# The tail of the feed-forward down projection: split order, PSUM banks and waits of the last sixteen tiles

A Trainium2 kernel in raw Bass, reviewed for correctness before it was run.

## The reference

~~~python
import jax, jax.numpy as jnp
from jax import lax
import numpy as np
D_MODEL = 1024
BATCH = 1
SEQ = 1024
DEPTH = 1
N_META = 16
D_MIX = D_MODEL
LRU_WIDTH = D_MIX // 2
LRU_HEADS = 8
LRU_HEAD_DIM = LRU_WIDTH // LRU_HEADS
LRU_CONV = 4
LRU_C = 8.0
MLA_HEADS = 8
QK_NOPE = 64
QK_ROPE = 32
QK_DIM = QK_NOPE + QK_ROPE
V_DIM = (D_MIX - LRU_WIDTH) // MLA_HEADS
Q_LORA = 256
KV_LORA = 128
ROPE_THETA = 10000.0
Q_BLOCK = 128
D_FF = 2816
FFN_CONV = 3
EPS = 1e-6
NEG_INF = -1e30
IN_COLS = 2 * LRU_WIDTH + Q_LORA + KV_LORA + QK_ROPE
kernel_name = "hymba_rglru_mla_convglu_encoder"
def rmsnorm(x, g):
    xf = x.astype(jnp.float32)
    y = xf * lax.rsqrt(jnp.mean(xf * xf, axis=-1, keepdims=True) + EPS)
    return (y * g.astype(jnp.float32)).astype(x.dtype)
def dwconv(x, w, b, left):
    K = w.shape[0]
    T = x.shape[1]
    xp = jnp.pad(x, ((0, 0), (left, K - 1 - left), (0, 0)))
    y = xp[:, 0:T] * w[0]
    for k in range(1, K):
        y = y + xp[:, k:k + T] * w[k]
    return y + b
def rope(x, pos):
    R = x.shape[-1]
    inv_freq = ROPE_THETA ** (-jnp.arange(0, R, 2, dtype=jnp.float32) / R)
    ang = pos[:, None] * inv_freq[None, :]
    cos = jnp.cos(ang)[:, None, :]
    sin = jnp.sin(ang)[:, None, :]
    xf = x.astype(jnp.float32)
    x1, x2 = xf[..., :R // 2], xf[..., R // 2:]
    out = jnp.concatenate([x1 * cos - x2 * sin, x1 * sin + x2 * cos], axis=-1)
    return out.astype(x.dtype)
def _lin_combine(left, right):
    a1, b1 = left
    a2, b2 = right
    return a1 * a2, a2 * b1 + b2
def rg_lru_bidir(xc, w_a, b_a, w_x, b_x, lam):
    B, T, W = xc.shape
    xf = xc.astype(jnp.float32)
    xh = xf.reshape(B, T, LRU_HEADS, LRU_HEAD_DIM)
    r = jax.nn.sigmoid(jnp.einsum('bthi,nhij->nbthj', xh, w_a.astype(jnp.float32)).reshape(2, B, T, W)
                       + b_a.astype(jnp.float32)[:, None, None, :])
    i = jax.nn.sigmoid(jnp.einsum('bthi,nhij->nbthj', xh, w_x.astype(jnp.float32)).reshape(2, B, T, W)
                       + b_x.astype(jnp.float32)[:, None, None, :])
    log_a = -LRU_C * r * jax.nn.softplus(-lam.astype(jnp.float32))[:, None, None, :]
    a = jnp.exp(log_a)
    u = jnp.sqrt(-jnp.expm1(2.0 * log_a)) * (i * xf[None])
    _, h_fwd = lax.associative_scan(_lin_combine, (a[0], u[0]), axis=1)
    _, h_bwd = lax.associative_scan(_lin_combine, (a[1], u[1]), axis=1, reverse=True)
    return (h_fwd + h_bwd).astype(xc.dtype)
def block_attention(q, k, v):
    B, T, H, Dk = q.shape
    n_blocks = -(-T // Q_BLOCK)
    T_pad = n_blocks * Q_BLOCK
    pad = ((0, 0), (0, T_pad - T), (0, 0), (0, 0))
    q, k, v = jnp.pad(q, pad), jnp.pad(k, pad), jnp.pad(v, pad)
    key_valid = jnp.arange(T_pad) < T
    scale = 1.0 / np.sqrt(Dk).astype(np.float32)
    qb = q.reshape(B, n_blocks, Q_BLOCK, H, Dk).transpose(1, 0, 2, 3, 4)
    def one_block(qblk):
        s = jnp.einsum('bqhd,bkhd->bhqk', qblk, k).astype(jnp.float32) * scale
        s = jnp.where(key_valid[None, None, None, :], s, NEG_INF)
        p = jax.nn.softmax(s, axis=-1).astype(v.dtype)
        return jnp.einsum('bhqk,bkhd->bqhd', p, v)
    o = lax.map(one_block, qb)
    o = o.transpose(1, 0, 2, 3, 4).reshape(B, T_pad, H, v.shape[-1])
    return o[:, :T]
def setup_inputs(seed: int = 0) -> dict:
    key = jax.random.key(seed)
    ks = jax.random.split(key, 32)
    f32 = jnp.float32
    def nrm(k, shape, fan_in):
        return jax.random.normal(k, shape, f32) * (fan_in ** -0.5)
    def gain(k, shape):
        return 1.0 + 0.02 * jax.random.normal(k, shape, f32)
    L = DEPTH
    a0 = jax.random.uniform(ks[10], (L, 2, LRU_WIDTH), f32, 0.9, 0.999)
    return {
        "x": jax.random.normal(ks[0], (BATCH, SEQ, D_MODEL), f32),
        "meta_tokens": jax.random.normal(ks[1], (N_META, D_MODEL), f32),
        "norm_mix_g": gain(ks[2], (L, D_MODEL)),
        "w_in": nrm(ks[3], (L, D_MODEL, IN_COLS), D_MODEL),
        "conv_lru_w": nrm(ks[4], (L, LRU_CONV, LRU_WIDTH), LRU_CONV),
        "conv_lru_b": 0.01 * jax.random.normal(ks[5], (L, LRU_WIDTH), f32),
        "lru_w_a": nrm(ks[6], (L, 2, LRU_HEADS, LRU_HEAD_DIM, LRU_HEAD_DIM), LRU_HEAD_DIM),
        "lru_b_a": 0.1 * jax.random.normal(ks[7], (L, 2, LRU_WIDTH), f32),
        "lru_w_x": nrm(ks[8], (L, 2, LRU_HEADS, LRU_HEAD_DIM, LRU_HEAD_DIM), LRU_HEAD_DIM),
        "lru_b_x": 0.1 * jax.random.normal(ks[9], (L, 2, LRU_WIDTH), f32),
        "lru_lambda": jnp.log(a0) - jnp.log1p(-a0),
        "lru_gate_g": gain(ks[11], (L, LRU_WIDTH)),
        "q_latent_g": gain(ks[12], (L, Q_LORA)),
        "w_uq": nrm(ks[13], (L, Q_LORA, MLA_HEADS * QK_DIM), Q_LORA),
        "kv_latent_g": gain(ks[14], (L, KV_LORA)),
        "w_ukv": nrm(ks[15], (L, KV_LORA, MLA_HEADS * (QK_NOPE + V_DIM)), KV_LORA),
        "q_norm_g": gain(ks[16], (L, QK_DIM)),
        "k_norm_g": gain(ks[17], (L, QK_DIM)),
        "mla_out_g": gain(ks[18], (L, MLA_HEADS * V_DIM)),
        "w_out": nrm(ks[19], (L, D_MIX, D_MODEL), D_MIX),
        "norm_ffn_g": gain(ks[20], (L, D_MODEL)),
        "w_ffn_up": nrm(ks[21], (L, D_MODEL, 2 * D_FF), D_MODEL),
        "conv_ffn_w": nrm(ks[22], (L, FFN_CONV, D_FF), FFN_CONV),
        "conv_ffn_b": 0.01 * jax.random.normal(ks[23], (L, D_FF), f32),
        "w_ffn_down": nrm(ks[24], (L, D_FF, D_MODEL), D_FF),
    }
def reference(x, meta_tokens, norm_mix_g, w_in, conv_lru_w, conv_lru_b, lru_w_a, lru_b_a,
              lru_w_x, lru_b_x, lru_lambda, lru_gate_g, q_latent_g, w_uq, kv_latent_g, w_ukv,
              q_norm_g, k_norm_g, mla_out_g, w_out, norm_ffn_g, w_ffn_up, conv_ffn_w,
              conv_ffn_b, w_ffn_down):
    B = x.shape[0]
    meta = jnp.broadcast_to(meta_tokens.astype(x.dtype)[None], (B, N_META, D_MODEL))
    h = jnp.concatenate([meta, x], axis=1)
    T = h.shape[1]
    pos = jnp.arange(T, dtype=jnp.float32)
    splits = np.cumsum([LRU_WIDTH, LRU_WIDTH, Q_LORA, KV_LORA]).tolist()
    for l in range(DEPTH):
        hn = rmsnorm(h, norm_mix_g[l])
        proj = hn @ w_in[l]
        x_lru, g_lru, c_q, c_kv, k_pe = jnp.split(proj, splits, axis=-1)
        xc = dwconv(x_lru, conv_lru_w[l], conv_lru_b[l], left=LRU_CONV // 2)
        y_lru = rg_lru_bidir(xc, lru_w_a[l], lru_b_a[l], lru_w_x[l], lru_b_x[l], lru_lambda[l])
        y_lru = y_lru * jax.nn.gelu(g_lru)
        q = (rmsnorm(c_q, q_latent_g[l]) @ w_uq[l]).reshape(B, T, MLA_HEADS, QK_DIM)
        kv = (rmsnorm(c_kv, kv_latent_g[l]) @ w_ukv[l]).reshape(B, T, MLA_HEADS, QK_NOPE + V_DIM)
        k_nope, v = kv[..., :QK_NOPE], kv[..., QK_NOPE:]
        k_rope = jnp.broadcast_to(k_pe[:, :, None, :], (B, T, MLA_HEADS, QK_ROPE))
        k = jnp.concatenate([k_nope, k_rope], axis=-1)
        q = rmsnorm(q, q_norm_g[l])
        k = rmsnorm(k, k_norm_g[l])
        q = jnp.concatenate([q[..., :QK_NOPE], rope(q[..., QK_NOPE:], pos)], axis=-1)
        k = jnp.concatenate([k[..., :QK_NOPE], rope(k[..., QK_NOPE:], pos)], axis=-1)
        y_mla = block_attention(q, k, v).reshape(B, T, MLA_HEADS * V_DIM)
        y = jnp.concatenate([rmsnorm(y_lru, lru_gate_g[l]), rmsnorm(y_mla, mla_out_g[l])], axis=-1)
        h = h + y @ w_out[l]
        hn = rmsnorm(h, norm_ffn_g[l])
        gate, up = jnp.split(hn @ w_ffn_up[l], 2, axis=-1)
        gate = dwconv(gate, conv_ffn_w[l], conv_ffn_b[l], left=FFN_CONV // 2)
        h = h + (jax.nn.silu(gate) * up) @ w_ffn_down[l]
    return h[:, N_META:]
_drawn_inputs = setup_inputs
def setup_inputs(seed=0):
    import zlib
    import numpy as np
    out = dict(_drawn_inputs(seed))
    spreads = {}
    factors = {'lru_b_a': 4.846,
     'lru_b_x': 3.138,
     'lru_gate_g': 5.191,
     'q_latent_g': 5.53,
     'kv_latent_g': 3.043,
     'q_norm_g': 5.045,
     'k_norm_g': 5.48,
     'mla_out_g': 5.512,
     'norm_ffn_g': 5.176,
     'conv_ffn_b': 8.0}
    for name, (base, spread) in spreads.items():
        noise = np.random.default_rng([zlib.crc32(name.encode()), seed]).standard_normal(out[name].shape)
        drawn = base * np.exp(spread * noise) if base else spread * noise
        out[name] = __import__('jax').numpy.asarray(drawn.astype(out[name].dtype))
    for name, factor in factors.items():
        out[name] = (out[name] * factor).astype(out[name].dtype)
    return out
~~~

## The kernel before

This version passed the check below.

Parts that the change does not touch are left out, as marked.

~~~python
from contextlib import ExitStack
import numpy as np
import concourse.bass as bass
from concourse import mybir
F32 = mybir.dt.float32
F32R = mybir.dt.float32r
ACT = mybir.ActivationFunctionType
ALU = mybir.AluOpType
AX = mybir.AxisListType
P = 128
D = 1024
KD = D // P
META = 16
SEQ = 1024
T = META + SEQ
XT = SEQ // P
NT = XT + 1
LRU = 512
LF = LRU // P
TAPS = 4
LRU_C = 8.0
HEADS = 8
NOPE, ROPE = 64, 32
QK = NOPE + ROPE
VD = 64
QL, KVL = 256, 128
FF = 2816
NFF = FF // P
EPS = 1e-6
CH = [(0, 348), (348, 346), (694, 346)]
WORD = 4
def token_rows(i):
    return (P, META + P * i) if i < XT else (META, 0)
COLS = {}
# ... lines 35 to 39 left out
NCOL = _at
class Place:
    BASE = 1152
# ... lines 43 to 55 left out
def chain(eng, sem):
# ... lines 57 to 61 left out
    return link
def split_products(nc, out, w_h, w_l, x_h, x_l, first, last):
    nc.tensor.matmul(out, w_h, x_h, start=first, stop=False)
    nc.tensor.matmul(out, w_h, x_l, start=False, stop=False)
    return nc.tensor.matmul(out, w_l, x_h, start=False, stop=last)
M_SMALL = 0
M_YL = 1400
M_A = M_YL + LF * T
WORDS = 57048
VW = 2 * VD + 2
M_V = M_A
M_QK = M_V + NT * HEADS * VW
# ... lines 74 to 86 left out
M_XN = M_A
M_WR = M_XN + 2 * KD * T
M_GW = M_2
M_XPAD = M_GW + 8 * P
M_XC0 = M_XPAD + 1048
M_XCS = M_XC0 + T
M_XC1 = M_XCS + 2 * T
M_LRU = M_XC1 + T
M_GEL = M_LRU + 6 * T
M_C = M_GEL + T
M_CSQ = M_C + 6 * T
M_KPE = M_CSQ + 3 * T
NQ, NKV = HEADS * QK, HEADS * (NOPE + VD)
M_UQ = M_GW
M_UKV = M_UQ + 4 * NQ
assert M_WR + 6 * KD * P <= M_2 and M_UKV + 2 * NKV <= M_XC1 and M_KPE + T <= WORDS
def front_phase(nc, place, con, yl, qk, v, bank, dram, sem):
# ... lines 104 to 113 left out
    A, X, W = ([place(f"lru_{name}{d}", M_LRU + T * (3 * d + i), (T,)) for d in range(2)]
# ... lines 115 to 145 left out
    ST = 48
    def col(name, i):
        return par[:, COLS[name] + i:COLS[name] + i + 1]
    LOAD_CH = [(0, META + 2 * P)] + [(META + 2 * P * c, 2 * P) for c in range(1, XT // 2)]
# ... lines 150 to 175 left out
    def wait_read(eng, u):
        if u in act_reads:
            eng.wait_ge(sem["read_act"], act_reads.index(u) + 1)
        else:
            eng.wait_ge(sem["read_dve"], dve_reads.index(u) + 1)
    def last_user(b, n):
        return next((units[m] for m in range(n - 1, -1, -1) if bank_no[m] == b), None)
    LOADS = [(META, 0)] + [(P, META + P * i) for i in range(XT)]
    NL = len(LOADS)
# ... lines 185 to 194 left out
    PARTS = [(P, slice(0, XT)), (META, slice(XT, NT))]
# ... lines 196 to 258 left out
    def gpsimd(pool):
# ... lines 260 to 275 left out
        for n, ts in PARTS:
            x, c, s = kpe[0:n, ts], cg[0:n, ts, 1], sg[0:n, ts, 1]
            nc.gpsimd.tensor_tensor(kr[0:n, ts], x, c, ALU.mult).then_inc(sem["kpe_rope"], 1)
            nc.gpsimd.tensor_tensor(kx[0:n, ts, 0:half], x[:, :, half:], s[:, :, 0:half], ALU.mult)\
              .then_inc(sem["kpe_rope"], 1)
# ... lines 281 to 283 left out
        for n, ts in PARTS:
            nc.gpsimd.tensor_tensor(kr[0:n, ts], kr[0:n, ts], kx[0:n, ts], ALU.add).then_inc(sem["kpe_rope"], 1)
        pool.wait_ge(sem["kpe_rope"], 8)
        wait_tile(pool, ("g", LF - 1))
# ... lines 288 to 299 left out
    def scalar(act):
# ... lines 301 to 438 left out
        for n, ts in PARTS:
            nc.scalar.activation(psq[0:n, ts], st_ps[0:n, ts, 16:16 + ROPE], ACT.Square).then_inc(sem["pe_sq"], 1)
        for n, ts in PARTS:
            nc.scalar.activation(kpe[0:n, ts], st_ps[0:n, ts, 16:16 + ROPE], ACT.Copy).then_inc(sem["kpe_tm"], 1)
        act.wait_ge(sem["uq_in"], 16)
        nc.scalar.activation(uq_h, uq_raw, ACT.Copy).then_inc(sem["uq_hi"], 1)
# ... lines 445 to 449 left out
        for n, ts in PARTS:
            nc.scalar.activation(r_kv[0:n, ts], r_kv[0:n, ts], ACT.Sqrt).then_inc(sem["kv_std"], 1)
        def head_std(i):
            st = stat[0:rows(i), i % 2]
# ... lines 454 to 473 left out
    def vector(dve):
# ... lines 475 to 523 left out
        def low_c(k, c):
            c0, cn = chunk(("c", k, c))
            g = col("q_g", k) if k < 2 else col("kv_g", 0)
            dve.wait_ge(sem["c_hi"], c_units.index(("c", k, c)) + 1)
            nc.vector.scalar_tensor_tensor(out=c_l[:, k, c0:c0 + cn], in0=ps(("c", k, c))[:, 0:cn], scalar=g,
                                           in1=f32(c_h[:, k, c0:c0 + cn]), op0=ALU.mult, op1=ALU.subtract)\
# ... lines 530 to 642 left out
        for n, ts in PARTS:
            nc.vector.reciprocal(r_kv[0:n, ts], r_kv[0:n, ts]).then_inc(sem["kv_rstd"], 1)
        dve.wait_ge(sem["tables"], 3)
        dve.wait_ge(sem["read_dve"], len(dve_reads))
        def rope_parts(i):
            n, b = rows(i), i % 2
# ... lines 649 to 803 left out
M_YM = M_2
M_ATT = M_YM + (KD // 2) * (SEQ + 2)
SLOTS = NT
STACK = 80
PAIRS = XT // 2
NB = 7
PC = NB * (KD // 2) * P
M_XH = M_YL
M_H = M_XH + PAIRS * PC
M_R1 = M_H + XT * D
M_XL = M_YM + (KD // 2) * (SEQ + 2) - 2 * PC
M_R2 = M_XL + PAIRS * PC
M_WO = M_R1
assert M_H >= M_QK and M_WO + KD * (D // 2) <= M_2 and M_R1 <= M_XL
BLOCKS = ("b11", "b21", "b22", "t1", "t3", "t2", "t4")
# ... lines 819 to 824 left out
def attention_out_phase(nc, place, con, qk, v, yl, ym, res_t, x_h, x_l, up_raw, s_h, s_l, halo, bank, dram, sem):
# ... lines 826 to 839 left out
    NX = 2 * HEADS
# ... lines 841 to 846 left out
    M_Z = at
    assert M_Z % 8 == 0
    SCALE = float(np.float32(1.0) / np.sqrt(np.float32(QK)))
# ... lines 850 to 855 left out
    PREPARE = {0: ("tq0", "", "", "tq1"), 1: ("", "tk0", "", ""), 2: ("tk1", "", "a0", "a1"), 3: ("a2", "a3", "a4", "tm"),
               4: ("a5", "x0", "a6", "a7"), 5: ("a8", "x1", "a9", "a10"), 6: ("a11", "x2", "a12", "a13"),
               7: ("a14", "a15", "am", "r"), 8: ("", "", "", "")}
    FIRST = dict(PREPARE)
    FIRST.update({4: ("a5", "", "a6", "a7"), 5: ("a8", "", "a9", "a10"), 6: ("a11", "", "a12", "a13"), 8: ("x0", "x1", "x2", "")})
    META_QUERIES = {5: ("xt", "", "", ""), 7: ("", "", "", "xo")}
    LRU_SUMS = {1: ("ys", "", "", "")}
    END = HEADS - 1
    NONE = ("", "", "", "")
# ... lines 865 to 877 left out
    BY_ACT = {"r", "x0", "x1", "x2"}
    HIGH = {"tq0": 1, "tq1": 1, "tk0": 1, "tk1": 1, "tm": 2, "xt": 1, "xo": 1}
# ... lines 880 to 907 left out
    G = HEADS * SLOTS
# ... lines 909 to 965 left out
    ORDER = [("L", j) for j in range(XT)] + [("X", 0)] + [("T", t) for t in range(XT)]
    GROUPS = [("M", 0), ("M", 1), ("A", 0), ("B", 0), ("A", 1), ("B", 1)]
# ... lines 968 to 974 left out
    Y_ALL = y_count("T", XT - 1)
    ALL = XT + 1 + len(GROUPS)
# ... lines 977 to 991 left out
    L_SLOT = {3: 0, 4: 1, 6: 2, 7: 3}
# ... lines 993 to 1010 left out
    NBLK = PAIRS * NB
# ... lines 1012 to 1511 left out
    def tensor(pe):
        def tile_of(i):
            return slice(P * i, P * i + P) if i < XT else slice(SEQ, T)
        def job(j):
# ... lines 1516 to 1539 left out
            elif kind[0] == "a":
                pe.wait_ge(sem["side_hi"], hi_upto(j))
                c, t = divmod(int(kind[1:]), XT)
                ins = nc.tensor.matmul(side, q_h[b][0:QK, tile_of(t)], k_h[b][0:QK, 512 * c:512 * c + 512],
                                       start=True, stop=True)
            elif kind == "ys":
                pe.wait_ge(sem["ysum"], 3)
                ins = sums_y(0, side)
            elif kind == "r":
                wait_read(pe, ("am", h))
                ins = nc.tensor.transpose(side[0:XT, 0:P], mx_all, ident)
            elif kind in ("x0", "x1", "x2"):
                c = int(kind[1])
                w = 512 if c < 2 else META
# ... lines 1554 to 1558 left out
                ins = nc.tensor.matmul(side[0:2, 0:w], q_h[b][0:QK, qs], k_l[b][:, ks], start=False, stop=True)
            elif kind == "xt":
                pe.wait_ge(sem["x_prob"], 1)
                for t in range(NT):
                    n = rows(t)
                    ins = nc.tensor.transpose(side[0:n, NX * t:NX * t + NX], x_row[:, P * t:P * t + n],
                                              ident[0:NX, 0:NX])
            elif kind == "xo":
                ins = meta_pv(HEADS - 1)
            ins.then_inc(sem["side_done"], 1)
# ... lines 1569 to 1583 left out
        def lru_products(j, k):
            if k == 0:
                pe.wait_ge(sem["y_lo"], y_count("L", j))
                if j == 0:
                    wait_read(pe, ("r", END))
                elif j == 2:
                    wait_read(pe, ("xt", END))
                elif j == 5:
                    wait_read(pe, ("xo", END))
                else:
# ... lines 1594 to 1596 left out
            yh, y_lo = split_of("L", j)
            ins = split_products(nc, lru_bank(j), yh[:, k, :], y_lo[:, k, :], *wo(0, k), k == 0, k == LF - 1)
            if k == LF - 1:
                ins.then_inc(sem["wo_mm"], 1)
        def place_job(h, s, js, i):
            if js[i]:
                job(js[i])
            elif h == END and s in (6, 7):
                meta_pv(4 * (s - 6) + i)
            if h == END and s in L_SLOT:
# ... lines 1607 to 1661 left out
        for k in range(LF):
            ins = split_products(nc, bank(4)[0:2], ymeta_h[:, k, :], ymeta_l[:, k, :], *wo(0, k), k == 0, k == LF - 1)
        ins.then_inc(sem["wo_mm"], 1)
        for q, (kind, t) in enumerate(GROUPS):
# ... lines 1666 to 1673 left out
            for k in range(LF):
                if t == 0:
                    pe.wait_ge(sem["wo_lo"], KD * c + LF * w + k + 1)
                ins = split_products(nc, bank(q % 4)[0:n], yh[:, LF * w + k, 0:n], y_lo[:, LF * w + k, 0:n],
                                     *wo(c, LF * w + k), k == 0, k == LF - 1)
                if k == LF - 1:
# ... lines 1680 to 1692 left out
def ffn_phase(nc, place, con, hn_m, wo_all, h, x_h, x_l, up_raw, s_h, s_l, halo, bank, dram, out, sem):
    HALF_D = D // 2
# ... lines 1695 to 1714 left out
    staged = [place(f"staged{b}", M_H + 2 * D * (2 + b), (4, HALF_D)) for b in range(2)]
    b11, t1, t2, b21 = (BLOCKS.index(n) for n in ("b11", "t1", "t2", "b21"))
    over_h, over_l = (place(n, o, (PAIRS, NB, HALF_D)) for n, o in (("last_sums_h", M_XH), ("last_sums_l", M_XL)))
    last_sum = {"21": over_h[:, :, b11], "11": over_l[:, :, b11], "22": over_h[:, :, t1], "12": h[:, 0:4, HALF_D:D]}
    last_b = [x[:, :, t2] for x in (x_h, x_l)]
    last_a = [x[:, :, b21] for x in (x_h, x_l)]
    summed = {q: dram["down_sums"][n] for n, q in enumerate(("11", "21", "22"))}
    gs = [place("gate0", M_R1, (SEQ + 4,)), place("gate1", at, (SEQ + 4,))]; at += SEQ + 8
# ... lines 1723 to 1730 left out
    HALF = SEQ // 2
    GROUPS = NFF // 2
    ND = 4 * 7
    raw = [up_raw[:, b].rearrange("p (k n) -> p k n", k=4) for b in range(4)]
    A11, A12, A21, A22 = range(4)
    PRODUCTS = [(0, "b11", 0, True), (1, "t1", 2, True), (2, "t2", 0, False), (3, "b21", 3, True), (0, "t3", 0, False),
                (3, "b22", 2, False), (2, "t4", 0, False)]
    N_A11, N_S1, N_A12, N_S2, N_S3, N_A22, N_S4 = range(1, 8)
    NEEDS = [N_A11, N_S1, N_S2, N_S2, N_S3, N_S4, N_S4]
    P1, P5, P6, P2, P7, P3, P4 = range(1, 8)
    SUM_S1, SUM_S3, SUM_S2, SUM_S4 = range(1, 5)
    R1, R5, R2, R21 = range(1, 5)
    E11, E22, E12, E21 = range(1, 5)
    PLACES = {"11": (0, 0), "22": (1, 1), "12": (0, 1), "21": (1, 0)}
    A_ORDER = ("11", "22", "12", "21")
# ... lines 1746 to 1751 left out
    def acc(j, a):
        b = PRODUCTS[j][2]
        return bank(a if b == 0 else b)
    def part(x, q, o=0):
        m, c = PLACES[q]
# ... lines 1757 to 1765 left out
    def act_reads(g, a, n):
        return 7 * g + 4 * a + n
    def dve_reads(g, a, n):
        return 6 * g + 3 * a + n
    SUM_A3, SUM_B3, SUM_A2, SUM_A1, SUM_B2, SUM_A4, SUM_B1, SUM_B4 = range(1, 9)
    ADDED_BY_DVE = {1: 0, 6: 4}
    STAGED = {0: 0, 2: 1, 3: 2, 4: 3, 5: 4}
    STAGE_OF = {0: 0, 2: 1, 3: 0, 4: 1, 5: 0}
    USE_OF = {0: 0, 2: 0, 3: 1, 4: 1, 5: 2}
    QUARTER = {0: "11", 2: "22", 3: "21", 4: "11", 5: "22"}
    SLOT = (0, 1, 2, 0, 1, 2, 1)
    FRESH = (0, 4, 5)
    LAST = GROUPS - 1
    LAST_TILES = [(q, i) for q in ("21", "11", "12", "22") for i in range(4)]
    def down_sums(g, n):
        return 8 * g + n
    def down_splits(g, k, b=1):
        return 14 * g + 2 * k + 1 + b
    def down_done(g, k, i=3):
        return ND * g + 4 * k + i + 1
    def down_added(g, k, i=3):
        return 4 + 8 * g + ADDED_BY_DVE[k] + i + 1
    def down_staged(g, k, p=1):
        return 10 * g + 2 * STAGED[k] + p + 1
    def stage_uses(g, k):
        b = STAGE_OF[k]
        return (3, 2)[b] * g + USE_OF[k]
    def last_read(n):
        return down_added(LAST - 1, 6) + n + 1
    def a_of(k):
        return (part(av, "11"), s2_a, part(av, "12"), part(av, "22"), part(av, "21"), part(av, "11"), s2_a)[k]
    def b_block(e, c):
        return b_raw[e][:, HALF_D * c:HALF_D * c + HALF_D]
    def b_of(k):
        return (b_block(0, 0), b_block(0, 0), b_block(0, 1), b_block(0, 0), b_block(1, 0), b_block(0, 1), b_block(1, 1))[k]
    def ready(eng, name, value):
        if not isinstance(value, int) or value > 0:
            eng.wait_ge(sem[name], value)
    def over_groups(eng, first, steady, last):
        first(0)
        with eng.Fori(1, GROUPS - 1) as g:
            steady(g)
        last(GROUPS - 1)
    def sync(sp):
        def load(n, b):
            sp.dma_start(up_raw[:, b], dram["w_up"][bass.ds(n, 1), b].rearrange("o p n -> p (o n)"))\
              .then_inc(sem["up_in"][b], 16)
        def load_unit(g, a):
            pg, pa = (g, 0) if a else (g - 1, 1)
            if isinstance(g, int):
                sp.wait_ge(sem["halo_sum"], 8)
            ready(sp, "up_lo", splits(pg, pa, N_S2))
            ready(sp, "up_sum", sums(pg, pa, SUM_S4))
            load(2 * g + a, A11)
            ready(sp, "up_lo", splits(pg, pa, N_S3))
# ... lines 1821 to 1825 left out
        def load_down(g):
            ready(sp, "dn_lo", 14 * g)
            for e in range(2):
                sp.dma_start(b_raw[e], dram["w_down"].rearrange("(t p) n -> t p n", p=P)[bass.ds(2 * g + e, 1)]
# ... lines 1830 to 1840 left out
        def load_sum(n, q, k, last_use):
            sp.wait_ge(sem["pr_mm"], products(LAST, 1, last_use))
            sp.wait_ge(sem["added"][STAGE_OF[k]], 16 * (stage_uses(LAST - 1, k) + 1))
            sp.wait_ge(sem["stored"], 16 * (3 + n))
            sp.dma_start(last_sum[q], summed[q].rearrange("p (i n) -> p i n", i=4)).then_inc(sem["stored"], 16)
# ... lines 1846 to 1849 left out
        for n, (q, i) in enumerate(LAST_TILES):
            r, c = P * (i + (4 if q[0] == "2" else 0)), HALF_D if q[1] == "2" else 0
            sp.wait_ge(sem["dn_read"], last_read(n))
            sp.dma_start(out[r:r + P, c:c + HALF_D], last_sum[q][:, i]).then_inc(sem["stored"], 16)
        sp.wait_ge(sem["stored"], 16 * (6 + 4 * 4))
    def gpsimd(pool):
# ... lines 1856 to 1873 left out
        def add_staged(g, k):
# ... lines 1875 to 1880 left out
            nc.gpsimd.dma_start(summed[QUARTER[k]], staged[b].rearrange("p i n -> p (i n)"), accum_op=ALU.add)\
              .then_inc(sem["added"][b], 16)
        for g in range(LAST):
            for k in STAGED:
                add_staged(g, k)
# ... lines 1886 to 1889 left out
    def scalar(act):
# ... lines 1891 to 1926 left out
        def high_a(g, k):
            if k == 0:
                act.wait_ge(sem["prod"], 4 * g + 1)
            if k == 1:
                ready(act, "dn_mm", down_done(g - 1, 6))
            if k >= 3:
                act.wait_ge(sem["dn_mm"], down_done(g, {3: 0, 4: 1, 5: 2, 6: 4}[k]))
            if k in (3, 4):
                act.wait_ge(sem["prod"], 4 * g + {3: 2, 4: 4}[k])
            if k in (1, 2, 5, 6):
                act.wait_ge(sem["dn_sum"], down_sums(g, {1: SUM_A2, 2: SUM_A3, 5: SUM_A1, 6: SUM_A4}[k]))
            nc.scalar.activation(a_slots[SLOT[k]][0], a_of(k), ACT.Copy).then_inc(sem["dn_hi"], 1)
        def high_b(g, k):
            if k in (0, 4, 6):
                act.wait_ge(sem["dn_in"][0 if k == 0 else 1], 16 * g + 16)
            else:
                act.wait_ge(sem["dn_sum"], down_sums(g, {1: SUM_B2, 2: SUM_B3, 3: SUM_B4, 5: SUM_B1}[k]))
            nc.scalar.activation(b_slots[SLOT[k]][0], b_of(k), ACT.Copy).then_inc(sem["dn_hi"], 1)
        def high_down(g, k):
            high_a(g, k)
            high_b(g, k)
        def stage(g, k, p):
# ... lines 1949 to 1953 left out
            act.wait_ge(sem["dn_mm"], down_done(g, k, 2 * p + 1))
            nc.scalar.activation(staged[b][:, 2 * p:2 * p + 2, :], bank(4 + 2 * p, 2).rearrange("p (i n) -> p i n", i=2),
                                 ACT.Copy).then_inc(sem["dn_act"], 1)
        def tap(g, m):
            ready(act, "acc_dve", dve_reads(g, 0, E12))
            if m == 0:
                ready(act, "prod", 4 * g)
                act.wait_ge(sem["halo_mm"], g + 1)
                for e in range(2):
                    nc.scalar.activation(gs[e][:, 1:2], bank(1)[:, 2 * e:2 * e + 1], ACT.Copy).then_inc(sem["halo_in"], 1)
                act.wait_ge(sem["halo_in"], 2 * g + 3)
            else:
# ... lines 1966 to 1971 left out
        def unit_0(g, d=None):
            high_s3(g, 0)
            ready(act, "prod", 4 * g)
            read(g, 0, P1, 0, "11")
            if d is not None:
# ... lines 1977 to 2001 left out
        def unit_1(g, d=None, more=True):
# ... lines 2003 to 2027 left out
            if more:
                high_s1(g + 1, 0)
                high_a12(g + 1, 0)
                high_down(g, 0)
                high_s2(g + 1, 0)
        def last_high_b(e):
            act.wait_ge(sem["dn_in"][e], 16 * LAST + 16)
            act.wait_ge(sem["pr_mm"], products(LAST, 1, P6))
            nc.scalar.activation(last_b[0][:, 2 * e:2 * e + 2], b_raw[e].rearrange("p (c n) -> p c n", c=2), ACT.Copy)\
              .then_inc(sem["dn_hi"], 1)
        def last_high_a(n):
            act.wait_ge(sem["pr_mm"], products(LAST, 1, P2))
            act.wait_ge(sem["prod"], 4 * LAST + n + 1)
            nc.scalar.activation(last_a[0][:, n], part(av, A_ORDER[n]), ACT.Copy).then_inc(sem["dn_hi"], 1)
        high_s2(0, 0)
        act.wait_ge(sem["halo_t"], 1)
        nc.scalar.activation(halo, bank(1)[:, 0:2 * KD].rearrange("p (k n) -> p k n", n=2)[:, :, 1], ACT.Copy)\
          .then_inc(sem["halo_in"], 1)
        def first(g):
            unit_0(g)
            unit_1(g)
            act.wait_ge(sem["stored"], 16 * 3)
        def group(g):
            unit_0(g, g - 1)
            unit_1(g, g - 1)
        def last(g):
            unit_0(g, g - 1)
            unit_1(g, g - 1, False)
            for e in range(2):
                last_high_b(e)
            for n in range(4):
                last_high_a(n)
        over_groups(act, first, group, last)
    def vector(dve):
        dve.wait_ge(sem["hn"], NT)
        for m in range(2):
            ins = nc.vector.memset(gs[m][:, SEQ + 2:SEQ + 4], 0.0)
        ins.then_inc(sem["dn_read"], 4)
        dve.wait_ge(sem["dn_read"], 4)
        def col(name, i):
            return par[:, bass.ds(COLS[name] + i, 1)]
        def low(slot, x, count):
            dve.wait_ge(sem["up_hi"], count)
            nc.vector.tensor_tensor(s_l[slot], x, f32(s_h[slot]), ALU.subtract).then_inc(sem["up_lo"], 1)
        def low_a11(g, a):
            low(0, raw[A11], splits(g, a, N_A11))
        def sum_s1(g, a):
            ready(dve, "pr_mm", products(g, a, P5 - 7))
            for b in (A21, A22):
                dve.wait_ge(sem["up_in"][b], 32 * g + 16 * a + 16)
            nc.vector.tensor_tensor(s1, raw[A21], raw[A22], ALU.add).then_inc(sem["up_sum"], 1)
        def sum_s3(g, a):
            if a == 0:
                dve.wait_ge(sem["halo_sum"], 8 * g + 4)
            dve.wait_ge(sem["up_sum"], sums(g, a, SUM_S1))
            nc.vector.tensor_tensor(raw[A21], raw[A11], raw[A21], ALU.subtract).then_inc(sem["up_sum"], 1)
        def sum_s2(g, a):
            dve.wait_ge(sem["up_sum"], sums(g, a, SUM_S3))
            dve.wait_ge(sem["up_lo"], splits(g, a, N_A11))
# ... lines 2087 to 2123 left out
        def evacuate(g, a, n, j, q):
            ready(dve, "pr_mm", products(g, a, n))
            ready(dve, "acc_act", act_reads(g, a, {"11": R1, "22": R5, "12": R2}[q]))
            nc.vector.tensor_tensor(target(g, a, q), acc(j, a), target(g, a, q), ALU.add).then_inc(sem["acc_dve"], 1)
        def product(g, n):
            q = A_ORDER[n]
            if n < 3:
                dve.wait_ge(sem["silu"], 2 * g + 1 + PLACES[q][0])
                dve.wait_ge(sem["acc_dve"], dve_reads(g, 1, n + 1))
                nc.vector.tensor_tensor(part(av, q), target(g, 1, q), part(cv, q), ALU.mult).then_inc(sem["prod"], 1)
            else:
                ready(dve, "pr_mm", products(g, 1, P4))
                nc.vector.tensor_tensor(part(av, q), acc(6, 1), part(cv, q), ALU.mult).then_inc(sem["prod"], 1)
        def low_a(g, k):
            dve.wait_ge(sem["dn_hi"], down_splits(g, k, 0))
            nc.vector.tensor_tensor(a_slots[SLOT[k]][1], a_of(k), f32(a_slots[SLOT[k]][0]), ALU.subtract).then_inc(sem["dn_lo"], 1)
        def low_b(g, k):
            dve.wait_ge(sem["dn_hi"], down_splits(g, k))
            nc.vector.tensor_tensor(b_slots[SLOT[k]][1], b_of(k), f32(b_slots[SLOT[k]][0]), ALU.subtract).then_inc(sem["dn_lo"], 1)
        def low_down(g, k):
            low_a(g, k)
# ... lines 2145 to 2147 left out
        def sum_a3(g):
            dve.wait_ge(sem["prod"], 4 * g + 3)
            down_sum(part(av, "12"), part(av, "11"), part(av, "12"), ALU.subtract)
        def sum_b3(g):
# ... lines 2152 to 2157 left out
        def sum_a1(g):
            dve.wait_ge(sem["dn_sum"], down_sums(g, SUM_A2))
            dve.wait_ge(sem["dn_lo"], down_splits(g, 0, 0))
            down_sum(part(av, "11"), s2_a, part(av, "11"), ALU.add)
        def sum_b2(g):
            dve.wait_ge(sem["dn_sum"], down_sums(g, SUM_B3))
            dve.wait_ge(sem["dn_lo"], down_splits(g, 0))
            down_sum(b_block(0, 0), b_block(0, 1), b_block(0, 0), ALU.add)
        def sum_a4(g):
            dve.wait_ge(sem["prod"], 4 * g + 4)
            dve.wait_ge(sem["dn_sum"], down_sums(g, SUM_A1))
            dve.wait_ge(sem["dn_lo"], down_splits(g, 1, 0))
            down_sum(s2_a, part(av, "21"), s2_a, ALU.subtract)
        def sum_b1(g):
            dve.wait_ge(sem["dn_sum"], down_sums(g, SUM_B2))
            dve.wait_ge(sem["dn_lo"], down_splits(g, 2))
            down_sum(b_block(0, 1), b_block(1, 1), b_block(0, 0), ALU.subtract)
        def sum_b4(g):
            dve.wait_ge(sem["dn_sum"], down_sums(g, SUM_B1))
            dve.wait_ge(sem["dn_lo"], down_splits(g, 1))
            down_sum(b_block(0, 0), b_block(1, 0), b_block(0, 0), ALU.subtract)
        def taps(g, m, k):
# ... lines 2180 to 2185 left out
        def add_down(g, k):
            for i in range(4):
                r = h[:, i, HALF_D:D]
                if i == 0:
                    dve.wait_ge(sem["dn_read"], down_added(g, k, -1))
                dve.wait_ge(sem["dn_mm"], down_done(g, k, i))
                nc.vector.tensor_tensor(r, bank(4 + i), r, ALU.add).then_inc(sem["dn_read"], 1)
        def next_sums(g, a):
            sum_s1(g, a)
# ... lines 2195 to 2217 left out
            evacuate(g, 0, P3, 5, "12")
            low_a12(g, 1)
            sum_s4(g, 1)
            taps(g, 0, 1)
            taps(g, 0, 2)
            taps(g, 1, 1)
            taps(g, 1, 2)
            low_s2(g, 1)
            if d is not None:
                low_down(d, 4)
        def unit_1(g, d=None, more=True):
            low_s3(g, 1)
            if d is not None:
                low_down(d, 5)
            if more:
                halo_part(g + 1, 0)
            low_a22(g, 1)
            if d is not None:
                low_down(d, 6)
            evacuate(g, 1, P2, 3, "11")
            product(g, 0)
            low_s4(g, 1)
            evacuate(g, 1, P7, 4, "22")
            product(g, 1)
            if more:
                low_a11(g + 1, 0)
                next_sums(g + 1, 0)
            else:
                last_low_b(0)
                last_low_a(0)
                last_low_b(1)
                last_low_a(1)
            evacuate(g, 1, P3, 5, "12")
            product(g, 2)
            if more:
                low_a12(g + 1, 0)
                low_down(g, 0)
            else:
                last_low_a(2)
            product(g, 3)
            if more:
                sum_a3(g)
                sum_b3(g)
                sum_a2(g)
            if d is not None:
                add_down(d, 6)
            if more:
                low_s2(g + 1, 0)
                halo_part(g + 1, 1)
                sum_s4(g + 1, 0)
        def last_low_b(e):
            dve.wait_ge(sem["dn_hi"], down_splits(LAST - 1, 6) + e + 1)
            nc.vector.tensor_tensor(last_b[1][:, 2 * e:2 * e + 2], b_raw[e].rearrange("p (c n) -> p c n", c=2),
                                    f32(last_b[0][:, 2 * e:2 * e + 2]), ALU.subtract).then_inc(sem["dn_lo"], 1)
        def last_low_a(n):
            dve.wait_ge(sem["dn_hi"], down_splits(LAST - 1, 6) + n + 3)
            nc.vector.tensor_tensor(last_a[1][:, n], part(av, A_ORDER[n]), f32(last_a[0][:, n]), ALU.subtract)\
              .then_inc(sem["dn_lo"], 1)
        def last_add(n):
            q, i = LAST_TILES[n]
            r = last_sum[q][:, i]
            if i == 0:
                if q == "12":
                    dve.wait_ge(sem["dn_read"], down_added(LAST - 1, 6))
                else:
                    dve.wait_ge(sem["stored"], 16 * (4 + ("21", "11", "22").index(q)))
            dve.wait_ge(sem["dn_mm"], down_done(LAST - 1, 6) + n + 1)
            nc.vector.tensor_tensor(r, bank(4 + n % 4), r, ALU.add).then_inc(sem["dn_read"], 1)
        dve.wait_ge(sem["halo_in"], 1)
        halo_part(0, 0)
        halo_part(0, 1)
        dve.wait_ge(sem["up_lo"], N_S2)
        dve.wait_ge(sem["up_sum"], SUM_S4)
        def first(g):
            unit_0(g)
            unit_1(g)
        def group(g):
            unit_0(g, g - 1)
            unit_1(g, g - 1)
        def last(g):
            unit_0(g, g - 1)
            unit_1(g, g - 1, False)
            last_low_a(3)
            for n in range(len(LAST_TILES)):
                last_add(n)
        over_groups(dve, first, group, last)
    def bank_free(pe, g, a, j):
        if j == 0:
            if a == 0:
                ready(pe, "acc_act", act_reads(g - 1, 0, R21))
            else:
                ready(pe, "prod", 4 * g)
                pe.wait_ge(sem["halo_in"], 2 * g + 3)
        if j == 1:
            ready(pe, "acc_dve", dve_reads(g, 0, E12) if a else dve_reads(g - 1, 1, E12))
        if j == 2:
            ready(pe, "acc_act", act_reads(g, a, R1))
        if j == 3:
            ready(pe, "acc_dve", dve_reads(g, 0, E11) if a else dve_reads(g - 1, 1, E11))
        if j == 4:
            ready(pe, "acc_act", act_reads(g, a, R2))
        if j == 5:
            ready(pe, "acc_act", act_reads(g, a, R5))
        if j == 6:
            ready(pe, "acc_dve", dve_reads(g, a, E22))
    def unit_product(pe, g, a, j):
        slot, name, _, fresh = PRODUCTS[j]
        pe.wait_ge(sem["up_lo"], splits(g, a, NEEDS[j]))
        bank_free(pe, g, a, j)
        o = acc(j, a).rearrange("p (i n) -> p i n", i=PAIRS)
        b = BLOCKS.index(name)
        for k in range(4):
            xs = [x[:, :, b, P * k:P * k + P] for x in (x_h, x_l)]
# ... lines 2331 to 2339 left out
    def tensor(pe):
        def halo_product(g):
            pe.wait_ge(sem["halo_sum"], 8 * g + 8)
            ready(pe, "prod", 4 * g)
            for m in range(2):
                ins = nc.tensor.matmul(bank(1)[:, 2 * m:2 * m + 2], hacc[:, m, :], ones[:, 0:2], start=True, stop=True)
            ins.then_inc(sem["halo_mm"], 1)
        def unit(g, a, d=None):
            for j in range(len(PRODUCTS)):
                unit_product(pe, g, a, j).then_inc(sem["pr_mm"], 1)
                if a == 0 and j == 3:
                    halo_product(g)
                if d is not None and (7 * a + j) % 2:
                    down(d, (7 * a + j) // 2)
        def first_unit():
            pe.wait_ge(sem["hn_lo"], 3 * NB + 4)
            pe.wait_ge(sem["h_done"], wo_all)
            unit_product(pe, 0, 0, 1).then_inc(sem["pr_mm"], 1)
            pe.wait_ge(sem["hn"], NT)
            for k in range(KD):
                ins = nc.tensor.transpose(bank(1)[:, 2 * k:2 * k + 2], hn_m[0:2, P * k:P * k + P], con["ident"][0:2, 0:2])
            ins.then_inc(sem["halo_t"], 1)
            pe.wait_ge(sem["hn_lo"], 4 * NB)
            for j in range(2, len(PRODUCTS)):
                unit_product(pe, 0, 0, j).then_inc(sem["pr_mm"], 1)
                if j == 4:
                    halo_product(0)
        def last_product(n):
            q, i = LAST_TILES[n]
            t, c = q[0] == "2", q[1] == "2"
            if i == 0:
                pe.wait_ge(sem["dn_lo"], down_splits(LAST - 1, 6) + (5 if n == 0 else 6))
            pe.wait_ge(sem["dn_read"], last_read(n - 4))
            for e in range(2):
                a = A_ORDER.index({(0, 0): "11", (1, 1): "22", (0, 1): "12", (1, 0): "21"}[e, int(t)])
                ts = slice(P * i, P * i + P)
                ins = split_products(nc, bank(4 + n % 4), last_a[0][:, a, ts], last_a[1][:, a, ts],
                                     last_b[0][:, 2 * e + c], last_b[1][:, 2 * e + c], e == 0, e == 1)
            ins.then_inc(sem["dn_mm"], 1)
        def down(g, k):
            pe.wait_ge(sem["dn_lo"], down_splits(g, k))
            (a_h, a_l), (w_h, w_l) = a_slots[SLOT[k]], b_slots[SLOT[k]]
            for i in range(4):
                if k - 1 in STAGED:
                    pe.wait_ge(sem["dn_act"], down_staged(g, k - 1, i // 2))
                else:
                    pe.wait_ge(sem["dn_read"], down_added(g, 1, i) if k else down_added(g, 1, i) - 4)
                ts = slice(P * i, P * i + P)
                terms = ((a_h, w_h), (a_h, w_l), (a_l, w_h))
                for n, (x, w) in enumerate(terms):
                    ins = nc.tensor.matmul(bank(4 + i), x[:, ts], w, start=k in FRESH and n == 0, stop=n == 2,
                                           skip_group_check=k not in FRESH)
                ins.then_inc(sem["dn_mm"], 1)
        def first(g):
            first_unit()
            unit(g, 1)
        def group(g):
            unit(g, 0, g - 1)
            unit(g, 1, g - 1)
        def last(g):
            group(g)
            for n in range(len(LAST_TILES)):
                last_product(n)
        over_groups(pe, first, group, last)
    return {"sync": sync, "gpsimd": gpsimd, "scalar": scalar, "vector": vector, "tensor": tensor,
            "scalar_first": scalar_first, "tensor_first": tensor_first}
SEMS = """par_in ident_in x_meta_in mix_g_in gw_in con_in uq_in ukv_in ones pads x_sq x_var x_std xn x_t x_hi x_lo w_hi w_lo
# ... lines 2407 to 2410 left out
x_prob res_a res_b wo_lo wo_hi res_in y_hi y_lo ysq ysum y_var y_std yss_mm wo_mm h_done h_sq h_var h_std hn
hn_t hn_hi hn_lo up_hi up_lo dn_hi dn_lo conv_a conv2 silu prod dn_sum
dn_act dn_mm dn_read stored tok_sum halo_t halo_in halo_sum halo_mm up_sum pr_mm acc_act acc_dve conv_b""".split()
def build(nc, dram, out):
    with ExitStack() as ctx:
        place = Place(nc)
        con = constants(place)
        sem = {n: ctx.enter_context(nc.semaphore(n)) for n in SEMS}
        sem["xt_in"] = [ctx.enter_context(nc.semaphore(f"xt_in{b}")) for b in range(4)]
        sem["wo_a"] = [ctx.enter_context(nc.semaphore(f"wo_a{b}")) for b in range(4)]
        sem["wo_in"] = [ctx.enter_context(nc.semaphore(f"wo_in{b}")) for b in range(4)]
        sem["up_in"] = [ctx.enter_context(nc.semaphore(f"up_in{b}")) for b in range(4)]
        sem["added"] = [ctx.enter_context(nc.semaphore(f"added{b}")) for b in range(2)]
        sem["dn_in"] = [ctx.enter_context(nc.semaphore(f"dn_in{b}")) for b in range(2)]
        sem["w_in"] = [ctx.enter_context(nc.semaphore(f"w_in{b}")) for b in range(3)]
        all_banks = ctx.enter_context(nc.psum_tensor("banks", [P, 8 * 512], F32))
        def bank(b, n=1):
            return all_banks[:, 512 * b:512 * (b + n)]
        yl = place("y_lru", M_YL, (LF, T))
        qk = place("qk", M_QK, (NT, 2 * HEADS * QK))
        v = place("v", M_V, (NT, HEADS * VW), F32R)
        front = front_phase(nc, place, con, yl, qk, v, bank, dram, sem)
        ym = place("y_mla", M_YM, (KD // 2, SEQ + 2))
        h = place("h", M_H, (XT, D))
        x_h, x_l, up_raw, s_h, s_l = norm_maps(place)
        halo = place("halo", con["late"], (KD,))
        attention = attention_out_phase(nc, place, con, qk, v, yl, ym, h, x_h, x_l, up_raw, s_h, s_l, halo, bank, dram, sem)
        ffn = ffn_phase(nc, place, con, attention["hn_meta"], attention["groups"], h, x_h, x_l, up_raw, s_h, s_l, halo, bank, dram, out, sem)
        with nc.Block() as block:
            @block.sync
# ... lines 2441 to 2517 left out
def kernel(**inputs):
# ... lines 2519 to 2522 left out
    for name, a in _pack(inputs).items():
        arrays[f"in_{name}"] = a
        dram[name] = nc.dram_tensor(f"in_{name}", a.shape, mybir.dt.from_np(a.dtype), kind="ExternalInput").ap()
    dram["recip"] = nc.dram_tensor("recip", (SEQ,), F32, kind="Internal").ap()
    dram["down_sums"] = nc.dram_tensor("down_sums", (3, P, 4 * (D // 2)), F32, kind="Internal").ap()
    out = nc.dram_tensor("out_0", (SEQ, D), F32, kind="ExternalOutput").ap()
# ... lines 2529 to 2532 left out
~~~

## The change

The sixteen output tiles of the last group should rotate over all eight PSUM banks instead of banks 4 to 7, so that the first four products no longer wait for the final Strassen sums in banks 4 to 7 to be added. The high and low splits of the last operands are reordered through `LAST_SPLITS`, so the "21" tiles can start once both `b` halves and `a` parts 1 and 2 are split. New per-tile waits tie each of the first four tiles to the last reader of the bank it takes over.

~~~diff
--- before.py
+++ after.py
@@ -1789,8 +1789,13 @@
         return 10 * g + 2 * STAGED[k] + p + 1
     def stage_uses(g, k):
         b = STAGE_OF[k]
         return (3, 2)[b] * g + USE_OF[k]
+    LAST_SPLITS = [("b", 0), ("a", 1), ("b", 1), ("a", 2), ("a", 0), ("a", 3)]
+    def last_split(kind, n):
+        return down_splits(LAST - 1, 6) + LAST_SPLITS.index((kind, n)) + 1
+    def last_bank(n):
+        return bank((0, 1, 3, 2, 4, 5, 6, 7)[n % 8])
     def last_read(n):
         return down_added(LAST - 1, 6) + n + 1
     def a_of(k):
         return (part(av, "11"), s2_a, part(av, "12"), part(av, "22"), part(av, "21"), part(av, "11"), s2_a)[k]
@@ -2052,12 +2057,10 @@
             unit_1(g, g - 1)
         def last(g):
             unit_0(g, g - 1)
             unit_1(g, g - 1, False)
-            for e in range(2):
-                last_high_b(e)
-            for n in range(4):
-                last_high_a(n)
+            for kind, n in LAST_SPLITS:
+                last_high_b(n) if kind == "b" else last_high_a(n)
         over_groups(act, first, group, last)
     def vector(dve):
         dve.wait_ge(sem["hn"], NT)
         for m in range(2):
@@ -2241,37 +2244,38 @@
             product(g, 1)
             if more:
                 low_a11(g + 1, 0)
                 next_sums(g + 1, 0)
-            else:
-                last_low_b(0)
-                last_low_a(0)
-                last_low_b(1)
-                last_low_a(1)
             evacuate(g, 1, P3, 5, "12")
             product(g, 2)
             if more:
                 low_a12(g + 1, 0)
                 low_down(g, 0)
             else:
+                last_low_b(0)
+                last_low_a(1)
+                last_low_b(1)
                 last_low_a(2)
             product(g, 3)
             if more:
                 sum_a3(g)
                 sum_b3(g)
                 sum_a2(g)
+            else:
+                last_low_a(0)
+                last_low_a(3)
             if d is not None:
                 add_down(d, 6)
             if more:
                 low_s2(g + 1, 0)
                 halo_part(g + 1, 1)
                 sum_s4(g + 1, 0)
         def last_low_b(e):
-            dve.wait_ge(sem["dn_hi"], down_splits(LAST - 1, 6) + e + 1)
+            dve.wait_ge(sem["dn_hi"], last_split("b", e))
             nc.vector.tensor_tensor(last_b[1][:, 2 * e:2 * e + 2], b_raw[e].rearrange("p (c n) -> p c n", c=2),
                                     f32(last_b[0][:, 2 * e:2 * e + 2]), ALU.subtract).then_inc(sem["dn_lo"], 1)
         def last_low_a(n):
-            dve.wait_ge(sem["dn_hi"], down_splits(LAST - 1, 6) + n + 3)
+            dve.wait_ge(sem["dn_hi"], last_split("a", n))
             nc.vector.tensor_tensor(last_a[1][:, n], part(av, A_ORDER[n]), f32(last_a[0][:, n]), ALU.subtract)\
               .then_inc(sem["dn_lo"], 1)
         def last_add(n):
             q, i = LAST_TILES[n]
@@ -2281,9 +2285,9 @@
                     dve.wait_ge(sem["dn_read"], down_added(LAST - 1, 6))
                 else:
                     dve.wait_ge(sem["stored"], 16 * (4 + ("21", "11", "22").index(q)))
             dve.wait_ge(sem["dn_mm"], down_done(LAST - 1, 6) + n + 1)
-            nc.vector.tensor_tensor(r, bank(4 + n % 4), r, ALU.add).then_inc(sem["dn_read"], 1)
+            nc.vector.tensor_tensor(r, last_bank(n), r, ALU.add).then_inc(sem["dn_read"], 1)
         dve.wait_ge(sem["halo_in"], 1)
         halo_part(0, 0)
         halo_part(0, 1)
         dve.wait_ge(sem["up_lo"], N_S2)
@@ -2296,9 +2300,8 @@
             unit_1(g, g - 1)
         def last(g):
             unit_0(g, g - 1)
             unit_1(g, g - 1, False)
-            last_low_a(3)
             for n in range(len(LAST_TILES)):
                 last_add(n)
         over_groups(dve, first, group, last)
     def bank_free(pe, g, a, j):
@@ -2367,14 +2370,23 @@
         def last_product(n):
             q, i = LAST_TILES[n]
             t, c = q[0] == "2", q[1] == "2"
             if i == 0:
-                pe.wait_ge(sem["dn_lo"], down_splits(LAST - 1, 6) + (5 if n == 0 else 6))
-            pe.wait_ge(sem["dn_read"], last_read(n - 4))
+                pe.wait_ge(sem["dn_lo"], last_split("a", 2 if t else 3))
+            if n == 0:
+                pe.wait_ge(sem["acc_dve"], dve_reads(LAST, 0, E22))
+            elif n < 3:
+                pe.wait_ge(sem["acc_dve"], dve_reads(LAST, 1, (E22, E11)[n - 1]))
+            elif n == 3:
+                pe.wait_ge(sem["prod"], 4 * LAST + 4)
+            elif n < 8:
+                pe.wait_ge(sem["dn_read"], down_added(LAST - 1, 6, n - 4))
+            else:
+                pe.wait_ge(sem["dn_read"], last_read(n - 8))
             for e in range(2):
                 a = A_ORDER.index({(0, 0): "11", (1, 1): "22", (0, 1): "12", (1, 0): "21"}[e, int(t)])
                 ts = slice(P * i, P * i + P)
-                ins = split_products(nc, bank(4 + n % 4), last_a[0][:, a, ts], last_a[1][:, a, ts],
+                ins = split_products(nc, last_bank(n), last_a[0][:, a, ts], last_a[1][:, a, ts],
                                      last_b[0][:, 2 * e + c], last_b[1][:, 2 * e + c], e == 0, e == 1)
             ins.then_inc(sem["dn_mm"], 1)
         def down(g, k):
             pe.wait_ge(sem["dn_lo"], down_splits(g, k))
~~~

## The check

The check is the build for the chip, then a run in the instruction-level simulator with its race detector on. The run must end, and the outputs must be finite and agree with the reference within bounds. The ways it can end:

A. it passes
B. a data race: two accesses to the same memory (SBUF, PSUM or DRAM) that nothing orders, a PSUM bank conflict among them
C. a semaphore race: a wait that different increments can meet, or an increment or clear that is not ordered with a wait and can change what the wait sees
D. deadlock or hang: instructions wait on each other for ever, whether the build finds the cycle, the simulator stops, or the run times out
E. NaN or inf turns up in an output or on the way
F. wrong values: finite, but they differ from the reference by more than the check allows
G. a read of memory that was never written or still holds another tile's data, or an access out of bounds
H. the build refuses the kernel: no space, an operand or instruction that the hardware rules do not allow, or a check of the builder such as low-precision accumulation
I. the chip stops the program with an error

## The review, before the run

Counts use L = LAST.

**Split order.** ACT issues b0, a1, b1, a2, a0, a3. DVE issues its low splits in the same order, so `dn_hi` and `dn_lo` rise from 14L by 1 to 6 in step with `last_split`. Tile "21" reads `last_a` 2 and 1 and both `last_b` halves, and it waits for +4, which is a2. Tiles "11" and "12" read `a` 0 and 3 and wait for +6. Tile "22" reads 2 and 1, so +4 is enough. These are correct.

**Deadlock.** ACT's a3 needs `prod` 4L+4. DVE issues `product(g, 3)` after low a2 and before low a0, and it needs only `pr_mm` P4. PE issues P4 and `down(d, 6)` before `last_product(0)`. `add_down(d, 6)` follows low a3 and needs only that `down`. There is no cycle.

**Split destinations.** `last_b` lies in block t2 and waits for P6. `last_a` lies in b21 and waits for P2. Both are unchanged and safe.

**Banks 4 to 7.** Tiles 4 to 7 wait for `down_added(LAST - 1, 6, n - 4)`, which matches `add_down` reading `bank(4 + i)`. Tiles 8 to 15 wait for `last_read(n - 8)`, the add that read the same bank eight tiles before. Both are safe.

**Banks 0 to 3.** `acc` puts j = 0, 2, 4, 6 in `bank(a)`, j = 1, 5 in bank 2 and j = 3 in bank 3.

- Tile 0 takes bank 0. Its explicit wait, unit 0's E22 (`acc_dve` 6L+2), does not cover ACT's R21 read of P4. PE has already waited for `acc_act` at `act_reads(L, 1, R1)` = 7L+5 in unit 1, above R21's 7L+4. This is safe.
- Tile 2 takes bank 3. Its last reader is evacuate "11" of unit 1, and the wait for E11 (6L+4) covers it.
- Tile 3 takes bank 2. Its last reader is evacuate "12". `prod` 4L+4 is later than that in DVE order, so this is safe and stronger than needed.
- Tile 1 takes bank 1 and waits only for `dve_reads(LAST, 1, E22)` = 6L+5. That is the read after j = 4. Then j = 6 accumulates into bank 1 again, because `PRODUCTS[6]` is `(2, "t4", 0, False)` and `acc(6, 1)` is `bank(1)`.

The last reader of bank 1 is `nc.vector.tensor_tensor(part(av, q), acc(6, 1), part(cv, q), ALU.mult)` in `product(g, 3)`. It increments `prod`, not `acc_dve`.

**Looking for another order for tile 1.** Tile 0's wait reaches `dn_lo` +4, which is low a2. DVE issues that just before `product(3)`, so it does not cover the product. Low a0 and a3, which come after the product, are +5 and +6, and PE first asks for +6 at tile 4. `prod` 4L+4 is first awaited at n == 3, two tiles too late. `dn_read` is not awaited before tile 4. `bank_free` protects bank 1 in the steady loop with `ready(pe, "prod", 4 * g)`, and tile 1 has no counterpart. Nothing orders PE's `start=True` write of bank 1 against DVE's read of it.

In likely timing, the 512-column read takes about 0.65 µs while tile 0's six matmuls take over 1 µs. The values may therefore come out right. A detector that follows semaphores would still report the pair. The Trainium skill's page on PSUM says that two engines on one bank and quadrant at once raise a collision rather than being arbitrated, so luck in timing is no protection.

**Rest.** `last_add` and `last_product` use the same `last_bank(n)`. `dn_mm` still rises once per tile. Each tile starts fresh with `e == 0`. Shapes, dtypes and numerics are unchanged. The stores use the unchanged `last_read(n)`.

The least trusted place is the wait of tile 1, `(E22, E11)[n - 1]`, together with bank 1 in `last_bank`.

Chances: A 7%, B 86%, C 1%, D 2%, E 0.5%, F 2%, G 0.5%, H 0.5%, I 0.5%.

Forecast: B

## The result

The version failed with a data race.

~~~text
PsumBankConflict: PSUM bank conflict (core 0): PE WRITE(banks) and the earlier DVE READ(banks) both use PSUM bank 1, partitions 0-31, and nothing orders them: the earlier instruction is DVE instruction #1532 and engine PE is only synchronized with DVE instructions through #1531. Two engines may not access one 2048-byte PSUM bank within the same 32-partition quadrant at the same time, reads included and whether or not their bytes overlap (here partitions 0-127 on DVE and 0-127 on PE): the bank is one single-ported RAM per partition and the hardware does not arbitrate. On trn2 the NEFF runs to completion and NRT reports TRAINIUM_NC_ERROR_TYPE_PSUM_COLLISION (NRT_EXEC_COMPLETED_WITH_ERR, code 1004), a colliding read can return corrupted data and a colliding Activation or DVE write is mostly dropped; measured for every pairing of a PE write, an Activation read or write and a DVE read or write in one block, clean across quadrants and across banks. Order the two with a semaphore wait, or put them on different banks. (neuron-cc's scheduler fences such pairs, in a pass concourse does not run; Tile serializes the accesses to each PSUM bank.)
Prior Instruction I-4872 : DVE TensorTensor wait:S[pr_mm]>=154 out=[dt.float32@act1_218_set:[[1024, 128], [1, 512]]] in=[dt.float32@banks_set+512:[[4096, 128], [1, 512]], dt.float32@gate_conv1_241_set:[[1024, 128], [1, 512]]] op=AluOpType.mult  update:S[prod]++1
Current Instruction I-10106 :  PE Matmult wait:S[acc_dve]>=65 out=[dt.float32@banks_set+512:[[4096, 128], [1, 512]]] in=[dt.float32r@x_hi_123_set+2560:[[14336, 128], [1, 512]], dt.float32r@x_hi_123_set+7808:[[14336, 128], [1, 128]]] start_tensor_calc=True stop_tensor_calc=False tile_size=(128, 128) tile_position=(0, 0) 
~~~

## The repair

A later version passed the same check. Against the failing version:

~~~diff
--- before.py
+++ after.py
@@ -1788,19 +1788,19 @@
     def down_staged(g, k, p=1):
         return 10 * g + 2 * STAGED[k] + p + 1
     def stage_uses(g, k):
         b = STAGE_OF[k]
         return (3, 2)[b] * g + USE_OF[k]
     LAST_SPLITS = [("b", 0), ("a", 1), ("b", 1), ("a", 2), ("a", 0), ("a", 3)]
     def last_split(kind, n):
         return down_splits(LAST - 1, 6) + LAST_SPLITS.index((kind, n)) + 1
     def last_bank(n):
-        return bank((0, 1, 3, 2, 4, 5, 6, 7)[n % 8])
+        return bank((0, 3, 2, 1, 4, 5, 6, 7)[n % 8])
     def last_read(n):
         return down_added(LAST - 1, 6) + n + 1
     def a_of(k):
         return (part(av, "11"), s2_a, part(av, "12"), part(av, "22"), part(av, "21"), part(av, "11"), s2_a)[k]
     def b_block(e, c):
         return b_raw[e][:, HALF_D * c:HALF_D * c + HALF_D]
     def b_of(k):
         return (b_block(0, 0), b_block(0, 0), b_block(0, 1), b_block(0, 0), b_block(1, 0), b_block(0, 1), b_block(1, 1))[k]
     def ready(eng, name, value):
@@ -2367,21 +2367,21 @@
                 unit_product(pe, 0, 0, j).then_inc(sem["pr_mm"], 1)
                 if j == 4:
                     halo_product(0)
         def last_product(n):
             q, i = LAST_TILES[n]
             t, c = q[0] == "2", q[1] == "2"
             if i == 0:
                 pe.wait_ge(sem["dn_lo"], last_split("a", 2 if t else 3))
             if n == 0:
-                pe.wait_ge(sem["acc_dve"], dve_reads(LAST, 0, E22))
+                pe.wait_ge(sem["acc_act"], act_reads(LAST, 0, R21))
             elif n < 3:
-                pe.wait_ge(sem["acc_dve"], dve_reads(LAST, 1, (E22, E11)[n - 1]))
+                pe.wait_ge(sem["acc_dve"], dve_reads(LAST, 1, (E11, E12)[n - 1]))
             elif n == 3:
                 pe.wait_ge(sem["prod"], 4 * LAST + 4)
             elif n < 8:
                 pe.wait_ge(sem["dn_read"], down_added(LAST - 1, 6, n - 4))
             else:
                 pe.wait_ge(sem["dn_read"], last_read(n - 8))
             for e in range(2):
                 a = A_ORDER.index({(0, 0): "11", (1, 1): "22", (0, 1): "12", (1, 0): "21"}[e, int(t)])
                 ts = slice(P * i, P * i + P)
~~~

## Which parts matter

Each of these was run through the same check:

- only the part of the repair at lines 1797 to 1797 (from `return bank((0, 1, 3, 2, 4, 5, 6, 7)[n % 8])`) of the failing version: passed the check
- only the part of the repair at lines 2376 to 2378 (from `pe.wait_ge(sem["acc_dve"], dve_reads(LAST, 0, E22))`) of the failing version: failed with a data race, as before

## Why

The fault is the pairing of bank 1 with tile 1's wait in the last group's tail. `last_bank(n)` returns `bank((0, 1, 3, 2, 4, 5, 6, 7)[n % 8])`, so tile 1 writes bank 1. Its only new wait is `pe.wait_ge(sem["acc_dve"], dve_reads(LAST, 1, (E22, E11)[n - 1]))` with E22.

`NFF` is 22, so `GROUPS` is 11 and `LAST` is 10. The wait is 6·10 + 3·1 + 2 = 65, which is the `wait:S[acc_dve]>=65` on the reported Matmult. The operand offsets confirm the tile. In `last_a`, part "12" of row block 1 sits at 2·3584 + 512 + 128 = 7808. `last_b` index 0 sits at 5·512 = 2560. These belong to tile 1, first half (`e` = 0).

Value 65 marks the evacuation of product 4 (t3). In unit 1, product 6 (t4) then writes bank 1 again: its entry is `(2, "t4", 0, False)`, and `acc(6, 1)` is `bank(1)`. The reader of that result is `product(g, 3)`: `nc.vector.tensor_tensor(part(av, q), acc(6, 1), part(cv, q), ALU.mult)`. It increments `prod`, not `acc_dve`. The tool shows exactly this instruction: input `banks_set+512`, `op=AluOpType.mult`, update `S[prod]`. Its `pr_mm>=154` fits 14·10 + 7 + 7 (P4), though the body of `products` is left out.

No other wait covers that read. Tile 0 waits for `last_split("a", 2)`, the fourth last-group increment of `dn_lo`. In `unit_1`, `last_low_a(2)` directly precedes `product(g, 3)`. That fits the tool's statement that PE is synchronized only through DVE #1531 while the read is #1532. PE first waits for `prod` 44 at tile 3.

Repair line 1797 decides the case. Run alone it passes. With `(0, 3, 2, 1, 4, 5, 6, 7)`, each early tile is covered even by the failing version's waits:

- Tile 1 takes bank 3. Its last reader is evacuation "11" of unit 1 at 64, and the wait for 65 covers it.
- Tile 2 takes bank 2. Its last reader is evacuation "12" at 66. The wait for 64 does not reach it, but tile 0's wait on `dn_lo` does, because DVE issues that evacuation before the last-group low splits.
- Tile 3 takes bank 1. It waits for `prod` 44, the increment of `product(g, 3)` itself.

This is a cure: the write of bank 1 now follows the completion of its last read through a semaphore.

Lines 2376 to 2378 are not needed to pass. They make each wait name the true last reader: R21 for bank 0, E11 for bank 3, E12 for bank 2. The failing version already ordered bank 0, because unit 1's third product waits for `acc_act` at `act_reads(10, 1, R1)` = 75, and R21 of unit 0 is 74. Those lines without line 1797 were run and failed with a data race, as before. By the code, tile 1 then still writes bank 1 with no wait on `prod`.

Keeping the old bank order and making tile 1 wait for `prod` 44 should also work (not run).

The evidence does not settle whether the two accesses overlapped in simulated time. The report is about missing order.

## On a chip

The hazard is real on a chip, because the Trainium skill's page on PSUM says that a TensorE write and a VectorE read of one bank and quadrant at once are not arbitrated, raise error 1004 and can return wrong data to the reader. Whether they would overlap depends on timing: tile 0's six matmuls run between the `dn_lo` wait and tile 1, so the read may well have finished first. No chip run is shown.

## The review in hindsight

The review was right in letter, bank and instruction pair. The deciding step was to list every user of bank 1 in unit 1 instead of accepting that the `acc_dve` wait named a bank 1 reader. This showed that "j = 6 accumulates into bank 1 again" and that its reader "increments `prod`, not `acc_dve`".

The second step closed the escape routes. It placed low a2 immediately before `product(g, 3)` in DVE order, so tile 0's wait on `dn_lo` stops one instruction short. The tool's #1531 against #1532 agrees with this.

It also cleared tile 0 correctly: the E22 wait does not name bank 0's last reader, but an earlier `acc_act` wait covers it. That fits the passing run of line 1797 alone, which keeps the E22 wait. No real flaw appears in the parts the result tests.

## What to carry to other kernels

When an epilogue takes over PSUM banks from a main loop, list every write and read of each bank to the end of the loop, and check that the new write is ordered after the last access of every engine that uses the bank. An accumulator bank may be evacuated several times, and the final read may be fused into another instruction that increments a different semaphore. A wait for an increment from the reader's engine does not cover that engine's instructions after the one that increments, so place that instruction against the reader in program order. Reordering the banks so that the one freed last is reused last can supply the order with the waits already there.
